# A change to a kernel

A Trainium2 kernel in raw Bass for eight cores. Each change is traced through the code before it is run; then its result is given, and at the end why.

## The reference

~~~python
import jax, jax.numpy as jnp
from jax import lax
import numpy as np
D_MODEL = 2048
BATCH = 4
SEQ = 8192
DEPTH = 1
DEC_BATCH = 1
DEC_SEQ = 16384
PAST_LEN = 128
GRID_W = 64
NA_KH = 8
NA_KW = 16
H_A = 16
DH_A = 64
D_A = H_A * DH_A
H_B = 16
DH_B = 64
D_B = H_B * DH_B
CHUNK = 128
D_MIX = D_A + D_B
D_IN_MIX = 3 * D_A + 2 * D_B
D_FF = 5632
EPS = 1e-6
kernel_name = "hymba_natten_gmlp_macaron_encoder"
def rmsnorm(x, g):
    x32 = x.astype(jnp.float32)
    y = x32 * lax.rsqrt(jnp.mean(x32 * x32, axis=-1, keepdims=True) + EPS)
    return (y * g.astype(jnp.float32)).astype(x.dtype)
def swiglu(h, w_in, w_out):
    gate, up = jnp.split(h @ w_in, 2, axis=-1)
    return (jax.nn.silu(gate) * up) @ w_out
def neighbourhood_attention(q, k, v, rpb):
    b, t, h, dh = q.shape
    rows = t // GRID_W
    kh = min(NA_KH, rows)
    qg = q.reshape(b, rows, GRID_W, h, dh)
    kg = k.reshape(b, rows, GRID_W, h, dh)
    vg = v.reshape(b, rows, GRID_W, h, dh)
    r = jnp.arange(rows)
    row_start = jnp.clip(r - kh // 2, 0, rows - kh)
    key_rows = row_start[:, None] + jnp.arange(kh)[None, :]
    k_blk = jnp.take(kg, key_rows, axis=1)
    v_blk = jnp.take(vg, key_rows, axis=1)
    c = jnp.arange(GRID_W)
    col_start = jnp.clip(c - NA_KW // 2, 0, GRID_W - NA_KW)
    col_off = c[None, :] - c[:, None]
    col_valid = (c[None, :] >= col_start[:, None]) & (c[None, :] < col_start[:, None] + NA_KW)
    row_off = key_rows - r[:, None]
    ri = (row_off + NA_KH - 1)[:, None, :, None]
    ci = (jnp.clip(col_off, -(NA_KW - 1), NA_KW - 1) + NA_KW - 1)[None, :, None, :]
    bias = rpb[:, ri, ci].astype(jnp.float32)
    bias = jnp.where(col_valid[None, :, None, :], bias, -jnp.inf)
    scale = dh ** -0.5
    s = jnp.einsum('brqhd,brkwhd->bhrqkw', qg, k_blk).astype(jnp.float32) * scale + bias
    p = jax.nn.softmax(s.reshape(b, h, rows, GRID_W, kh * GRID_W), axis=-1)
    p = p.reshape(b, h, rows, GRID_W, kh, GRID_W).astype(v.dtype)
    o = jnp.einsum('bhrqkw,brkwhd->brqhd', p, v_blk)
    return o.reshape(b, t, h * dh)
def spatial_gating(u, g, gate_norm, w_s, b_s):
    b, t, _ = u.shape
    g = rmsnorm(g, gate_norm)
    gc = g.reshape(b, t // CHUNK, CHUNK, H_B, DH_B)
    mixed = jnp.einsum('hpq,bcqhd->bcphd', w_s, gc) + b_s.T[None, None, :, :, None]
    return u * mixed.reshape(b, t, D_B)
def encoder_layer(x, ffn1_norm, ffn1_w_in, ffn1_w_out, mix_norm, w_in_mix, q_norm, k_norm,
                  attn_rpb, gate_norm, w_spatial, b_spatial, out_norm_a, out_norm_b, w_out_mix,
                  ffn2_norm, ffn2_w_in, ffn2_w_out, final_norm):
    b, t, _ = x.shape
    x = x + 0.5 * swiglu(rmsnorm(x, ffn1_norm), ffn1_w_in, ffn1_w_out)
    h = rmsnorm(x, mix_norm)
    z = h @ w_in_mix
    q, k, v, u, g = jnp.split(z, [D_A, 2 * D_A, 3 * D_A, 3 * D_A + D_B], axis=-1)
    q = rmsnorm(q.reshape(b, t, H_A, DH_A), q_norm)
    k = rmsnorm(k.reshape(b, t, H_A, DH_A), k_norm)
    v = v.reshape(b, t, H_A, DH_A)
    a = neighbourhood_attention(q, k, v, attn_rpb)
    sg = spatial_gating(jax.nn.gelu(u, approximate=False), jax.nn.gelu(g, approximate=False),
                        gate_norm, w_spatial, b_spatial)
    o = jnp.concatenate([rmsnorm(a, out_norm_a), rmsnorm(sg, out_norm_b)], axis=-1) @ w_out_mix
    x = x + o
    x = x + 0.5 * swiglu(rmsnorm(x, ffn2_norm), ffn2_w_in, ffn2_w_out)
    return rmsnorm(x, final_norm)
def setup_inputs(seed: int = 0) -> dict:
    key = jax.random.key(seed)
    ks = jax.random.split(key, 22)
    f32 = jnp.float32
    def nrm(k, shape, scale):
        return jax.random.normal(k, shape, f32) * scale
    def gain(k, shape):
        return 1.0 + 0.05 * jax.random.normal(k, shape, f32)
    return {
        "x_prompt": nrm(ks[0], (BATCH, SEQ, D_MODEL), 1.0),
        "x_sample": nrm(ks[1], (DEC_BATCH, DEC_SEQ, D_MODEL), 1.0),
        "ffn1_norm": gain(ks[2], (DEPTH, D_MODEL)),
        "ffn1_w_in": nrm(ks[3], (DEPTH, D_MODEL, 2 * D_FF), D_MODEL ** -0.5),
        "ffn1_w_out": nrm(ks[4], (DEPTH, D_FF, D_MODEL), D_FF ** -0.5),
        "mix_norm": gain(ks[5], (DEPTH, D_MODEL)),
        "w_in_mix": nrm(ks[6], (DEPTH, D_MODEL, D_IN_MIX), D_MODEL ** -0.5),
        "q_norm": gain(ks[7], (DEPTH, DH_A)),
        "k_norm": gain(ks[8], (DEPTH, DH_A)),
        "attn_rpb": nrm(ks[9], (DEPTH, H_A, 2 * NA_KH - 1, 2 * NA_KW - 1), 0.1),
        "gate_norm": gain(ks[10], (DEPTH, D_B)),
        "w_spatial": nrm(ks[11], (DEPTH, H_B, CHUNK, CHUNK), CHUNK ** -0.5),
        "b_spatial": gain(ks[12], (DEPTH, H_B, CHUNK)),
        "out_norm_a": gain(ks[13], (DEPTH, D_A)),
        "out_norm_b": gain(ks[14], (DEPTH, D_B)),
        "w_out_mix": nrm(ks[15], (DEPTH, D_MIX, D_MODEL), D_MIX ** -0.5),
        "ffn2_norm": gain(ks[16], (DEPTH, D_MODEL)),
        "ffn2_w_in": nrm(ks[17], (DEPTH, D_MODEL, 2 * D_FF), D_MODEL ** -0.5),
        "ffn2_w_out": nrm(ks[18], (DEPTH, D_FF, D_MODEL), D_FF ** -0.5),
        "final_norm": gain(ks[19], (DEPTH, D_MODEL)),
    }
def reference(x_prompt, x_sample, ffn1_norm, ffn1_w_in, ffn1_w_out, mix_norm, w_in_mix, q_norm,
              k_norm, attn_rpb, gate_norm, w_spatial, b_spatial, out_norm_a, out_norm_b, w_out_mix,
              ffn2_norm, ffn2_w_in, ffn2_w_out, final_norm):
    def run(x):
        for l in range(DEPTH):
            x = encoder_layer(x, ffn1_norm[l], ffn1_w_in[l], ffn1_w_out[l], mix_norm[l], w_in_mix[l],
                              q_norm[l], k_norm[l], attn_rpb[l], gate_norm[l], w_spatial[l],
                              b_spatial[l], out_norm_a[l], out_norm_b[l], w_out_mix[l],
                              ffn2_norm[l], ffn2_w_in[l], ffn2_w_out[l], final_norm[l])
        return x
    y_prompt = run(x_prompt)
    y_sample = run(x_sample)
    return (y_prompt, y_sample)
~~~

## The kernel

This version passes the check below. Parts that the changes do not touch are left out, as marked.

~~~python
import numpy as np
import concourse.bass as bass
import concourse.mybir as mybir
from concourse.bass_utils import run_bass_kernel_spmd
F32 = mybir.dt.float32
BF16 = mybir.dt.bfloat16
AF = mybir.ActivationFunctionType
ALU = mybir.AluOpType
D = 2048
C = 16
DFF = 5632
HC = 44
T = 512
HT = 448
NEG = -30000.0
EPS = 1e-6
NCORES = 8
# ... lines 18 to 24 left out
class Res:
    __slots__ = ("w", "r", "name")
    def __init__(self, name=""):
        self.w = None
        self.r = {}
        self.name = name
class Sched:
    NDMA = 24
# ... lines 33 to 37 left out
        self.cnt = {}
# ... lines 39 to 48 left out
        self.last = {}
        self.n_inst = 0
        self.n_wait = 0
    def _new_sem(self, e):
        self.semgen[e] += 1
        self.sem[e] = self.nc.alloc_semaphore(f"s_{e}_{self.semgen[e]}")
        self.cnt[e] = 0
# ... lines 56 to 78 left out
    def op(self, e, fn, reads=(), writes=()):
        self._deps(e, reads, writes)
        inst = fn(self.eng[e])
        if self.cnt[e] >= self.SEM_MAX:
            self._new_sem(e)
        self.cnt[e] += 1
        inst.then_inc(self.sem[e], 1)
        tok = Tok(e, self.sem[e], self.cnt[e], (e, self.semgen[e]))
        for r in reads:
            r.r[e] = tok
        for w in writes:
            w.w = tok
            w.r = {}
        self.last[e] = tok
        self.n_inst += 1
        return tok
    def dma(self, q, out, in_, reads=(), writes=(), after=None):
        self._deps(q, reads, writes)
        if after is not None:
            self._wait(q, after)
        lo, hi = (0, 8) if q == "sp" else (8, self.NDMA)
        i = self.dma_rr_q.get(q, lo)
        self.dma_rr_q[q] = lo + (i + 1 - lo) % (hi - lo)
        key = ("dma", i)
        if self.dma_cnt[i] > 0:
            self._wait(q, Tok("dma", self.dma_sems[i], self.dma_cnt[i] * 16, key))
        inst = self.eng[q].dma_start(out=out, in_=in_)
        self.dma_cnt[i] += 1
        inst.then_inc(self.dma_sems[i], 16)
        tok = Tok("dma", self.dma_sems[i], self.dma_cnt[i] * 16, key)
        for r in reads:
            r.r[key] = tok
        for w in writes:
            w.w = tok
            w.r = {}
        self.n_inst += 1
        return tok
    def all_tokens(self):
        toks = list(self.last.values())
        for i in range(self.NDMA):
            if self.dma_cnt[i] > 0:
                toks.append(Tok("dma", self.dma_sems[i], self.dma_cnt[i] * 16, ("dma", i)))
# ... lines 121 to 127 left out
                self._wait(e, t)
    def finish(self):
        toks = self.all_tokens()
# ... lines 131 to 137 stand in the diff
    def dram_in(name, shape, dt=F32):
        return nc.dram_tensor(name, list(shape), dt, kind="ExternalInput").ap()
    def dram_scr(name, shape, dt):
        return nc.dram_tensor(name, list(shape), dt, kind="Internal").ap()
# ... lines 142 to 144 left out
    w1o = dram_in("w1o", [16, 128, 5632])
    wfm = dram_in("wfm", [24, 128, 2048])
    wtm = dram_in("wtm", [4, 128, 8192])
# ... lines 148 to 179 stand in the diff
    pad_res = Res()
    def arena(name, nbytes):
        return nc.sbuf_tensor(name, [128, nbytes // 4], F32).__enter__()
    def view(ar, off, dt, shape):
        n = 1
        for s_ in shape:
            n *= s_
        if dt == F32:
            ap = ar[:, off // 4: off // 4 + n]
        else:
            ap = ar[:, off // 4: off // 4 + n // 2].bitcast(BF16)
        if len(shape) == 2:
            ap = ap.rearrange("p (a b) -> p a b", a=shape[0], b=shape[1])
        elif len(shape) == 3:
            ap = ap.rearrange("p (a b c) -> p a b c", a=shape[0], b=shape[1], c=shape[2])
# ... lines 195 to 202 stand in the diff
        ps_rr[pool] += 1
        return psum[b], ps_res[b]
    CONST = arena("const", 18 * 1024)
    XA = arena("xa", 32768)
# ... lines 207 to 215 stand in the diff
            n = 1
            for s_ in shape:
                n *= s_
            nb = (n * (4 if dt == F32 else 2) + 31) // 32 * 32
            ap = view(ar, off[0], dt, shape)
            off[0] += nb
            assert off[0] <= size, off[0]
            return ap
        return alloc
    calloc = allocator(CONST, 18 * 1024)
# ... lines 226 to 243 stand in the diff
    GU = view(HIDA, 0, BF16, [8, T])
# ... lines 245 to 255 stand in the diff
        n = (nbytes + 4095) // 4096
        if gpos[0] + n > NG:
# ... lines 258 to 262 left out
    def ring_load(src, dst, key, n):
        ap, rs = ring_get(2 * n)
        if first[0]:
            S.dma("pool", ap, src, writes=rs)
            S.dma("sp", dst, ap, reads=rs, writes=[wr(key)])
# ... lines 268 to 274 stand in the diff
    ACC_res = Res()
    RSTD = malloc(F32, [T])
    RSTD_res = Res()
    STMP = [malloc(F32, [T]) for _ in range(2)]
    STMP_res = [Res() for _ in range(2)]
    SGN = malloc(BF16, [8, T])
    SGN_res = Res()
    SSQ = malloc(F32, [8])
# ... lines 283 to 311 stand in the diff
            if i < NT:
                S.dma("pool", X[:, 4 * g:4 * g + 4, :].rearrange("p a b -> p (a b)"),
                      xin[i][:, g * 4 * T:(g + 1) * 4 * T], writes=X_res[4 * g:4 * g + 4])
            else:
                S.dma("pool", X[:, 4 * g:4 * g + 4, 0:HT],
                      xh[:, g * 4 * HT:(g + 1) * 4 * HT].rearrange("p (a b) -> p a b", a=4, b=HT),
                      writes=X_res[4 * g:4 * g + 4])
# ... lines 319 to 326 stand in the diff
    S.op("dve", lambda e: e.memset(blockones[0:64, 0:64], 1.0), writes=[const_res])
    S.op("dve", lambda e: e.memset(blockones[64:128, 64:128], 1.0), writes=[const_res])
    S.op("dve", lambda e: e.tensor_scalar(out=gv[:, 80:81], in0=gv[:, 80:81], scalar1=0.125, scalar2=None,
# ... lines 330 to 338 left out
    S.op("dve", lambda e: e.tensor_tensor(out=ggbO, in0=ht, in1=hm[:, 1024:2048], op=ALU.mult),
         reads=[seg[0], seg[1]], writes=[const_res])
    S.op("dve", lambda e: e.tensor_copy(out=wsT.rearrange("p a b -> p (a b)"), in_=hw),
# ... lines 342 to 349 stand in the diff
                         tbl[4 * h4:4 * h4 + 4].rearrange("h p f -> p h f"), ("tbl", h4)))
    for m in range(16):
        deferred.append((wmo_s[m], wmo[m], ("wmo", m)))
# ... lines 353 to 362 left out
    def norm_stat(c, x_ap, xr):
        w = x_ap.shape[-1]
        if c == 0:
            S.op("act", lambda e: e.activation(out=ACC[:, 0:w], in_=x_ap, func=AF.Square), reads=xr, writes=[ACC_res])
        else:
            sq, sr = SQ[c % 2], SQ_res[c % 2]
# ... lines 369 to 383 stand in the diff
                                                     in1=RSTD[:, 0:w], op0=ALU.mult, op1=ALU.mult),
             reads=xr + [RSTD_res, const_res], writes=ores)
    def norm_finish(xs, xres, gcol0, outs, ores, Dn):
# ... lines 387 to 389 left out
    def fm_norm(xs, xres, gcol0, outs, ores, Dn, stats_done=False):
        if not stats_done:
            for c in range(len(xs)):
# ... lines 393 to 399 stand in the diff
                    deferred_tail.pop(0)()
            slot, sres = ring_load([w1i, w2i][f][j], win_s[f][j], ("win", f, j), 4096)
            sv = slot.rearrange("p (gu kc col) -> p gu kc col", gu=2, kc=16, col=128)
            psg, prg = ps_get()
# ... lines 404 to 408 left out
            for kc in range(16):
                S.op("pe", lambda e, kc=kc: e.matmul(psu[:, 0:W], sv[:, 1, kc, :], H[:, kc, 0:W],
# ... lines 411 to 429 stand in the diff
            norm_stat(m, Xc[m][:, 0:W], [X_res[m]])
    def stage_a(i):
        halo = i == NT
        W = HT if halo else T
# ... lines 434 to 440 stand in the diff
                      reads=X_res[4 * g:4 * g + 4], writes=[x1_res[i][g]])
        fm_norm([x[:, 0:W] for x in Xc], XR, 16, [H[:, c, 0:W] for c in range(C)], [[r] for r in H_res], D, stats_done=True)
        if not halo:
            load_x(i + 1)
        nxt = [Xc[c][:, 0:WN] for c in range(C)]
# ... lines 446 to 461 left out
        for idx in range(24):
# ... lines 463 to 476 left out
            else:
                sq, sr = SQ[c % 2], SQ_res[c % 2]
                S.op("act", lambda e: e.activation(out=sq[:, 0:W], in_=ps[:, 0:W], func=AF.Square), reads=[pr], writes=[sr])
                if chain:
                    qk_chain(*chain.pop(0))
                chain.append((ps, pr, sq, sr, kd, c))
# ... lines 483 to 489 stand in the diff
            S.dma("pool", k_s[:, :, 0:256], KN[:, :, 0:256], reads=[seg[2]], writes=[kv_res[0]])
            S.dma("pool", k_s[:, :, NT * T + 256:NT * T + HT], KN[:, :, 256:HT], reads=[seg[2], pad_res],
# ... lines 492 to 500 left out
        for blk in range(4):
            M = min(128, W - blk * 128)
            vt, vr = VTOK[blk % 2], VTOK_res[blk % 2]
            for t in range(2):
                ps, pr = ps_get()
                for kc in range(16):
# ... lines 507 to 516 stand in the diff
            if not halo:
                t0 = 256 + i * T + blk * 128
                gran = 2 * i + 1 + blk // 2
# ... lines 520 to 526 stand in the diff
            return
        svs, srs = tm_weights(2)
        def g_proj(blk):
            pss = []
            for t in range(2):
                ps, pr = ps_get()
# ... lines 533 to 583 left out
        def tail(i=i):
            norm_finish(sg_x, sg_r, 72, [SGN[:, c, :] for c in range(8)], [[SGN_res]] * 8, 1024)
# ... lines 586 to 722 stand in the diff
        for b in range(8):
            G = grow0 + 8 * i + b
            st, ln = seq_of_row(G)
            rs = min(max(G - 4, st), st + ln - 8)
            for j in range(8):
                for a in range(2):
                    Gk = grow0 + 8 * i + 2 * j + a - 4
                    if rs <= Gk < rs + 8:
                        m[a, i, j, b] = 1.0
    full = np.repeat(m[:, None], 64, axis=1).reshape(128, NT * 64)
    return np.ascontiguousarray(full)
def fm_tiles(xt):
# ... lines 735 to 741 stand in the diff
    if grow0 - 4 >= 0:
        halo[0:256] = x_all[t0 - 256:t0]
    if grow0 + 8 * NT + 3 <= nrows_total:
# ... lines 745 to 751 stand in the diff
def prep_weights(ffn1_norm, ffn1_w_in, ffn1_w_out, mix_norm, w_in_mix, q_norm, k_norm, attn_rpb, gate_norm,
                 w_spatial, b_spatial, out_norm_a, out_norm_b, w_out_mix, ffn2_norm, ffn2_w_in, ffn2_w_out, final_norm):
# ... lines 754 to 762 left out
    gv = np.concatenate([
        fm(ffn1_norm[0], 16), fm(mix_norm[0], 16), fm(ffn2_norm[0], 16), fm(final_norm[0], 16),
        fm(out_norm_a[0], 8), fm(out_norm_b[0], 8),
        np.tile(np.asarray(q_norm[0], f32), 2)[:, None], np.tile(np.asarray(k_norm[0], f32), 2)[:, None]], axis=1)
    ggb = np.broadcast_to(np.asarray(gate_norm[0], f32), (128, 1024))
    wsT = np.asarray(w_spatial[0], f32).transpose(2, 0, 1).reshape(128, 16 * 128)
    bs = np.asarray(b_spatial[0], f32)
    bsT = np.repeat(bs.reshape(8, 2, 128), 64, axis=1).transpose(1, 0, 2).reshape(128, 8 * 128)
    wm = w_in_mix[0]
    return dict(
# ... lines 773 to 775 left out
        wmo=cols(w_out_mix[0], 128), w2i=win(ffn2_w_in[0]), w2o=cols(ffn2_w_out[0], 128),
        tbl=bias_table(np.asarray(attn_rpb[0], f32)),
# ... lines 778 to 786 stand in the diff
        return (-1000, 8)
    if G < 512:
# ... lines 789 to 795 left out
    consts = host_consts()
# ... lines 797 to 804 left out
~~~

## The check

Each version is built for the chip and then run in the instruction-level simulator with its race detector on. The run must end, and the outputs must be finite and agree with the reference within bounds. A version can fail by a data race, a semaphore race, a deadlock, NaN or inf, wrong values, a read of memory that it has not written, or a refusal by the build. The simulator fills memory that was never written with NaN and refuses most reads of bytes that still belong to an earlier tile. The race detector takes semaphore waits and drains, with what follows from them, as order. Queue order serves between TensorE's matmuls and transposes, except in the row-tile case below; on another engine it does not order a compute instruction's write after an earlier compute instruction's read, whatever the distance. It also counts as data races, when nothing orders them, two engines on one PSUM bank and 32-partition quadrant, reads included; two matmuls from different row tiles of one tiling mode into one bank and quadrant; and two Pool instructions in which different Q7 cores both read or both write the same 16 partitions, the cores being counted from each operand's start partition. A wait on an engine's compute instruction covers its earlier compute instructions. Most reads of SBUF or PSUM bytes last written under another tensor's name are refused, padding included.

## Change 1, to the kernel above

~~~diff
--- before.py
+++ after.py
@@ -131,7 +131,7 @@
         for t in toks:
             if t.kind != "sp":
                 self._wait("sp", t)
-def build_program(NT):
+def build_program(NT, tops, bots):
     nc = bass.Bass("TRN2", target_bir_lowering=False)
     S = Sched(nc)
     NTOK_EXT = NT * T + 512
@@ -148,32 +148,32 @@
     wmo = dram_in("wmo", [16, 128, 2048])
     w2i = dram_in("w2i", [HC, 128, 4096])
     w2o = dram_in("w2o", [16, 128, 5632])
-    tbl = dram_in("tbl", [16, 128, 1408])
+    tbl = dram_in("tbl", [16, 128, 1600])
     gv_d = dram_in("gv", [128, 82])
     ggb_d = dram_in("ggb", [128, 1024])
     hmask_d = dram_in("hmask", [128, 2048])
     wsT_d = dram_in("wsT", [128, 16 * 128])
     bsT_d = dram_in("bsT", [128, 8 * 128])
     wmask_d = dram_in("wmask", [128, NT * 64])
-    ident_d = dram_in("ident", [128, 128])
     y = nc.dram_tensor("y", [NT, 128, C * T], F32, kind="ExternalOutput").ap()
     win_s = [dram_scr(f"win_s{f}", [HC, 128, 4096], BF16) for f in range(2)]
     wout_s = [dram_scr(f"wout_s{f}", [16, 128, 5632], BF16) for f in range(2)]
     wfm_s = dram_scr("wfm_s", [24, 128, 2048], BF16)
     wtm_s = dram_scr("wtm_s", [4, 128, 8192], BF16)
     wmo_s = dram_scr("wmo_s", [16, 128, 2048], BF16)
-    tbl_s = dram_scr("tbl_s", [16, 128, 1408], BF16)
+    tbl_s = dram_scr("tbl_s", [16, 128, 1600], BF16)
     x1_s = dram_scr("x1_s", [NT, 128, C * T], F32)
-    q_s = dram_scr("q_s", [NT, 128, 8 * T], BF16)
+    q_s = dram_scr("q_s", [NT, 128, 16, T], BF16)
     sg_s = dram_scr("sg_s", [NT, 128, 8 * T], BF16)
     k_s = dram_scr("k_s", [128, 8, NTOK_EXT], BF16)
-    v_s = dram_scr("v_s", [NTOK_EXT, 1024], BF16)
+    v_s = dram_scr("v_s", [NTOK_EXT, 2048], BF16)
     wres = {}
     def wr(key):
         if key not in wres:
             wres[key] = Res()
         return wres[key]
     x1_res = [[Res() for _ in range(4)] for _ in range(NT)]
+    qz_res = [Res() for _ in range(NT)]
     q_res = [Res() for _ in range(NT)]
     sg_res = [Res() for _ in range(NT)]
     kv_res = [Res() for _ in range(2 * NT + 2)]
@@ -195,8 +195,8 @@
         return ap
     psum = [nc.psum_tensor(f"ps{i}", [128, 512], F32).__enter__()[:, :] for i in range(8)]
     ps_res = [Res(f"ps{i}") for i in range(8)]
-    ps_rr = {"all": 0, "s": 0, "o": 0}
-    PS_POOLS = {"all": list(range(8)), "s": [0, 1, 2, 3, 4], "o": [5, 6, 7]}
+    PS_POOLS = {"all": list(range(8)), "m": [0, 1, 7], "s": [2, 3, 4], "o": [5, 6]}
+    ps_rr = {k: 0 for k in PS_POOLS}
     def ps_get(pool="all"):
         lst = PS_POOLS[pool]
         b = lst[ps_rr[pool] % len(lst)]
@@ -207,9 +207,9 @@
     HA = arena("ha", 16384)
     HB = arena("hb", 16384)
     HIDA = arena("hida", 45056)
-    NG = 12
+    NG = 11
     WRA = arena("wra", NG * 4096)
-    MISC = arena("misc", 33 * 1024)
+    MISC = arena("misc", 37 * 1024)
     def allocator(ar, size):
         off = [0]
         def alloc(dt, shape):
@@ -226,18 +226,17 @@
     onesf = calloc(F32, [128])
     blockones = calloc(F32, [128])
     gv = calloc(F32, [82])
-    ggbE = calloc(F32, [1024])
-    ggbO = calloc(F32, [1024])
-    wsT = calloc(BF16, [16, 128])
-    bsT = calloc(F32, [8, 128])
+    ggb2 = calloc(F32, [2048])
+    ggbE, ggbO = ggb2[:, 0:1024], ggb2[:, 1024:2048]
+    wb2 = calloc(F32, [2048])
+    wsT = view(wb2, 0, BF16, [16, 128])
+    bsT = view(wb2, 4096, F32, [8, 128])
     epsb = calloc(F32, [1])
-    identb = calloc(BF16, [128])
     const_res = Res("const")
     X = view(XA, 0, F32, [C, T])
     X_res = [Res(f"x{c}") for c in range(C)]
     Hb = [view(HA, 0, BF16, [C, T]), view(HB, 0, BF16, [C, T])]
     Hb_res = [[Res() for c in range(C)] for _ in range(2)]
-    AT = view(HA, 0, F32, [8, T])
     XR = [[r] for r in X_res]
     HID = view(HIDA, 0, BF16, [HC, T])
     seg = [Res(f"seg{i}") for i in range(6)]
@@ -245,11 +244,6 @@
     QN = view(HIDA, 8192, BF16, [8, T])
     KN = view(HIDA, 16384, BF16, [8, T])
     SG = view(HIDA, 24576, F32, [8, T])
-    Q = view(HIDA, 0, BF16, [8, T])
-    K = view(HIDA, 8192, BF16, [8, 2 * T])
-    V = view(HIDA, 24576, BF16, [8, 1024])
-    AN = view(HIDA, 0, BF16, [8, T])
-    QH = [view(HIDA, 40960 + k * 1024, BF16, [T]) for k in range(4)]
     gran_res = [Res(f"ring{i}") for i in range(NG)]
     gpos = [0]
     def ring_get(nbytes):
@@ -268,7 +262,7 @@
         else:
             S.dma("sp", ap, dst, reads=[wr(key)], writes=rs)
         return ap, rs
-    malloc = allocator(MISC, 33 * 1024)
+    malloc = allocator(MISC, 37 * 1024)
     SQ = [malloc(F32, [T]) for _ in range(2)]
     SQ_res = [Res() for _ in range(2)]
     ACC = malloc(F32, [T])
@@ -283,29 +277,44 @@
     SSQ_res = Res()
     WM = [malloc(F32, [64]) for _ in range(2)]
     WM_res = [Res() for _ in range(2)]
-    tail_a = malloc(F32, [3072])
-    valloc_a = allocator(tail_a, 12288)
+    tail_a = malloc(F32, [4096])
+    valloc_a = allocator(tail_a, 16384)
     GG = valloc_a(F32, [1024])
     GG_res = Res()
     GNE = valloc_a(BF16, [1024])
     GNO = valloc_a(BF16, [1024])
     GN_res = Res()
     JUNK, JUNK_res = GNE, GN_res
-    VTOK = [valloc_a(BF16, [1024]) for _ in range(2)]
+    VTOK = [valloc_a(BF16, [8, 4, 64]) for _ in range(2)]
     VTOK_res = [Res() for _ in range(2)]
     GTMP = STMP[0].rearrange("p (a b) -> p a b", a=4, b=128)
     GTMP_res = STMP_res[0]
-    valloc_b = allocator(tail_a, 12288)
-    PT = [valloc_b(BF16, [T]) for _ in range(5)]
-    PT_res = [Res() for _ in range(5)]
+    valloc_b = allocator(tail_a, 16384)
+    S32 = [valloc_b(F32, [T]) for _ in range(2)]
+    S32_res = [Res() for _ in range(2)]
+    PT = [valloc_b(BF16, [T]) for _ in range(4)]
+    PT_res = [Res() for _ in range(4)]
+    RSC = valloc_b(F32, [T])
+    RSC_res = Res()
     RDEN = valloc_b(F32, [T])
     RDEN_res = Res()
-    RSC, RSC_res = STMP[1], STMP_res[1]
+    A32 = valloc_b(F32, [T])
+    A32_res = Res()
+    ACCA = valloc_b(F32, [T])
+    ACCA_res = Res()
     halloc = allocator(HB, 16384)
-    VH = [halloc(BF16, [8, 128]) for k in range(4)]
-    VH_res = [Res() for _ in range(4)]
-    BT = [halloc(BF16, [1408]) for _ in range(2)]
-    BT_res = [Res() for _ in range(2)]
+    KP = [halloc(BF16, [2 * T]) for _ in range(2)]
+    KP_res = [Res() for _ in range(2)]
+    VP = [halloc(BF16, [8, 128]) for _ in range(3)]
+    VP_res = [Res() for _ in range(3)]
+    QP = [halloc(BF16, [T]) for _ in range(3)]
+    QP_res = [Res() for _ in range(3)]
+    RSTDA = halloc(F32, [T])
+    RSTDA_res = Res()
+    AN = ggb2.bitcast(BF16).rearrange("p (a b) -> p a b", a=8, b=T)
+    AN_res = [Res() for _ in range(8)]
+    TP = [wb2[:, k * 512:(k + 1) * 512].bitcast(BF16) for k in range(4)]
+    TP_res = [Res() for _ in range(4)]
     Xc = [X[:, c, :] for c in range(C)]
     def load_x(i):
         for g in range(4):
@@ -319,8 +328,6 @@
     load_x(0)
     S.dma("sp", gv, gv_d, writes=[const_res])
     S.dma("sp", bsT.rearrange("p a b -> p (a b)"), bsT_d, writes=[const_res])
-    S.dma("sp", STMP[0][:, 0:128], ident_d, writes=[STMP_res[0]])
-    S.op("dve", lambda e: e.tensor_copy(out=identb, in_=STMP[0][:, 0:128]), reads=[STMP_res[0]], writes=[const_res])
     S.op("dve", lambda e: e.memset(onesf, 1.0), writes=[const_res])
     S.op("dve", lambda e: e.memset(epsb, EPS), writes=[const_res])
     S.op("dve", lambda e: e.memset(blockones, 0.0), writes=[const_res])
@@ -342,8 +349,14 @@
          reads=[seg[3]], writes=[const_res])
     S.op("dve", lambda e: e.memset(SGN, 0.0), writes=[SGN_res])
     S.dma("sp", k_s[:, :, NT * T + HT:NTOK_EXT], SGN[:, :, 0:64], reads=[SGN_res], writes=[pad_res])
-    S.dma("sp", v_s[NT * T + HT:NTOK_EXT, :], SGN[0:64, 0:2, :].rearrange("p a b -> p (a b)"), reads=[SGN_res],
+    S.dma("sp", v_s[NT * T + HT:NTOK_EXT, :], SGN[0:64, 0:4, :].rearrange("p a b -> p (a b)"), reads=[SGN_res],
           writes=[pad_res])
+    for i in range(NT):
+        for o in range(2):
+            S.dma("sp", q_s[i][64 - 64 * o:128 - 64 * o, o::2, :], SGN[64 - 64 * o:128 - 64 * o], reads=[SGN_res],
+                  writes=[qz_res[i]])
+    for k in range(2):
+        S.op("dve", lambda e, k=k: e.memset(VTOK[k], 1.0), writes=[VTOK_res[k]])
     deferred = []
     for h4 in range(4):
         deferred.append((tbl_s[4 * h4:4 * h4 + 4].rearrange("h p f -> p h f"),
@@ -369,15 +382,17 @@
             S.op("act", lambda e: e.activation(out=sq[:, 0:w], in_=x_ap, func=AF.Square), reads=xr, writes=[sr])
             S.op("dve", lambda e: e.tensor_tensor(out=ACC[:, 0:w], in0=ACC[:, 0:w], in1=sq[:, 0:w], op=ALU.add),
                  reads=[sr, ACC_res], writes=[ACC_res])
-    def norm_rstd(w, Dn):
-        ps, pr = ps_get()
-        S.op("pe", lambda e: e.matmul(ps[:, 0:w], onesf, ACC[:, 0:w], start=True, stop=True),
-             reads=[ACC_res, const_res], writes=[pr])
-        S.op("act", lambda e: e.activation(out=RSTD[:, 0:w], in_=ps[:, 0:w], func=AF.Ln, bias=epsb[:, 0:1],
+    def norm_rstd(w, Dn, acc=None, rstd=None, pool="all"):
+        ps, pr = ps_get(pool)
+        a, ar = acc or (ACC, ACC_res)
+        r, rr = rstd or (RSTD, RSTD_res)
+        S.op("pe", lambda e: e.matmul(ps[:, 0:w], onesf, a[:, 0:w], start=True, stop=True),
+             reads=[ar, const_res], writes=[pr])
+        S.op("act", lambda e: e.activation(out=r[:, 0:w], in_=ps[:, 0:w], func=AF.Ln, bias=epsb[:, 0:1],
                                            scale=1.0 / Dn),
-             reads=[pr, const_res], writes=[RSTD_res])
-        S.op("act", lambda e: e.activation(out=RSTD[:, 0:w], in_=RSTD[:, 0:w], func=AF.Exp, scale=-0.5),
-             reads=[RSTD_res], writes=[RSTD_res])
+             reads=[pr, const_res], writes=[rr])
+        S.op("act", lambda e: e.activation(out=r[:, 0:w], in_=r[:, 0:w], func=AF.Exp, scale=-0.5),
+             reads=[rr], writes=[rr])
     def norm_apply(c, x_ap, xr, gcol0, out, ores):
         w = x_ap.shape[-1]
         S.op("dve", lambda e: e.scalar_tensor_tensor(out=out, in0=x_ap, scalar=gv[:, gcol0 + c:gcol0 + c + 1],
@@ -393,7 +408,7 @@
                 norm_stat(c, xs[c], xres[c])
         norm_finish(xs, xres, gcol0, outs, ores, Dn)
     deferred_tail = []
-    def ffn(f, H, H_res, W, pace):
+    def ffn_in(f, H, H_res, W, pace, rstd=None):
         for j in range(HC):
             if j == 4:
                 while deferred_tail:
@@ -411,19 +426,33 @@
                                                      start=(kc == 0), stop=(kc == 15)),
                      reads=sres + [H_res[kc]], writes=[pru])
             st, sr = STMP[j % 2], STMP_res[j % 2]
-            S.op("act", lambda e: e.activation(out=st[:, 0:W], in_=psg[:, 0:W], func=AF.Silu), reads=[prg], writes=[sr])
+            if rstd is None:
+                S.op("act", lambda e: e.activation(out=st[:, 0:W], in_=psg[:, 0:W], func=AF.Silu), reads=[prg], writes=[sr])
+            else:
+                if j == 0:
+                    rstd()
+                S.op("dve", lambda e: e.tensor_tensor(out=st, in0=psg, in1=RSTD, op=ALU.mult),
+                     reads=[prg, RSTD_res], writes=[sr])
+                S.op("act", lambda e: e.activation(out=st, in_=st, func=AF.Silu), reads=[sr], writes=[sr])
+                S.op("dve", lambda e: e.tensor_tensor(out=st, in0=st, in1=RSTD, op=ALU.mult),
+                     reads=[sr, RSTD_res], writes=[sr])
             tok = S.op("dve", lambda e: e.tensor_tensor(out=HID[:, j, 0:W], in0=st[:, 0:W], in1=psu[:, 0:W], op=ALU.mult),
                        reads=[sr, pru], writes=[seg[j // 8]])
             if pace and j % 5 == 4:
                 conv_step(tok)
+    def ffn_out(f, W, side=None, every=7):
+        n = 0
         for m in range(16):
             slot, sres = ring_load([w1o, w2o][f][m], wout_s[f][m], ("wout", f, m), 5632)
             sv = slot.rearrange("p (j col) -> p j col", j=44, col=128)
-            ps, pr = ps_get()
+            ps, pr = ps_get("all" if side is None else "m")
             for j in range(HC):
                 S.op("pe", lambda e, j=j: e.matmul(ps[:, 0:W], sv[:, j, :], HID[:, j, 0:W], start=(j == 0),
                                                    stop=(j == HC - 1)),
                      reads=sres + [seg[j // 8]], writes=[pr])
+                n += 1
+                if side is not None and n % every == 0:
+                    next(side, None)
             S.op("dve", lambda e: e.scalar_tensor_tensor(out=Xc[m][:, 0:W], in0=ps[:, 0:W], scalar=0.5,
                                                          in1=Xc[m][:, 0:W], op0=ALU.mult, op1=ALU.add),
                  reads=[pr, X_res[m]], writes=[X_res[m]])
@@ -434,7 +463,8 @@
         H, H_res = Hb[i % 2], Hb_res[i % 2]
         HN, HN_res = Hb[(i + 1) % 2], Hb_res[(i + 1) % 2]
         WN = HT if i + 1 == NT else T
-        ffn(0, H, H_res, W, 1 <= i < NT)
+        ffn_in(0, H, H_res, W, 1 <= i < NT)
+        ffn_out(0, W)
         if not halo:
             for g in range(4):
                 S.dma("pool", x1_s[i][:, g * 4 * T:(g + 1) * 4 * T], X[:, 4 * g:4 * g + 4, :].rearrange("p a b -> p (a b)"),
@@ -483,7 +513,9 @@
         while chain:
             qk_chain(*chain.pop(0))
         if not halo:
-            S.dma("pool", q_s[i], QN.rearrange("p a b -> p (a b)"), reads=[seg[1]], writes=[q_res[i]])
+            for o in range(2):
+                S.dma("pool", q_s[i][64 * o:64 * o + 64, o::2, :], QN[64 * o:64 * o + 64], reads=[seg[1], qz_res[i]],
+                      writes=[q_res[i]])
             t0 = 256 + i * T
             S.dma("pool", k_s[:, :, t0:t0 + T], KN, reads=[seg[2]], writes=[kv_res[2 * i + 1], kv_res[2 * i + 2]])
         else:
@@ -507,10 +539,12 @@
                     S.op("pe", lambda e, kc=kc: e.matmul(ps[0:M], H[:, kc, blk * 128:blk * 128 + M], svs[t][:, kc, :],
                                                          start=(kc == 0), stop=(kc == 15)),
                          reads=srs[t] + [H_res[kc]], writes=[pr])
+                vdst = vt[0:M, 4 * t:4 * t + 4, 0:4:3, :]
+                vsrc = ps[0:M].rearrange("p (a b d) -> p a b d", a=4, b=2, d=64)
                 if t == 0:
-                    S.op("act", lambda e: e.activation(out=vt[0:M, 0:512], in_=ps[0:M], func=AF.Copy), reads=[pr], writes=[vr])
+                    S.op("act", lambda e: e.activation(out=vdst, in_=vsrc, func=AF.Copy), reads=[pr], writes=[vr])
                 else:
-                    S.op("dve", lambda e: e.tensor_copy(out=vt[0:M, 512:1024], in_=ps[0:M]), reads=[pr], writes=[vr])
+                    S.op("dve", lambda e: e.tensor_copy(out=vdst, in_=vsrc), reads=[pr], writes=[vr])
                 if not halo:
                     for c in (4 * blk + 2 * t, 4 * blk + 2 * t + 1):
                         norm_stat(c, nxt[c], XR[c])
@@ -520,7 +554,7 @@
             else:
                 t0 = blk * 128 if blk < 2 else NT * T + blk * 128
                 gran = 0 if blk < 2 else 2 * NT + 1
-            S.dma("pool", v_s[t0:t0 + M, :], vt[0:M, :], reads=[vr, pad_res], writes=[kv_res[gran]])
+            S.dma("pool", v_s[t0:t0 + M, :], vt[0:M].rearrange("p a b d -> p (a b d)"), reads=[vr, pad_res], writes=[kv_res[gran]])
         if halo:
             while conv["k"] < len(deferred):
                 conv_step(None)
@@ -586,137 +620,213 @@
             S.dma("pool", sg_s[i], SGN.rearrange("p a b -> p (a b)"), reads=[SGN_res], writes=[sg_res[i]])
         deferred_tail.append(tail)
     H, H_res = Hb[0], Hb_res[0]
-    Hc = [H[:, c, :] for c in range(C)]
-    HR = [[r] for r in H_res]
-    def stage_b_loads(i):
-        S.dma("pool", Q.rearrange("p a b -> p (a b)"), q_s[i], reads=[q_res[i]], writes=[seg[0]])
-        S.dma("pool", K, k_s[:, :, i * T:i * T + 2 * T], reads=kv_res[2 * i:2 * i + 4] + [pad_res], writes=[seg[1], seg[2]])
-        S.dma("pool", V, v_s[i * T:i * T + 2 * T, :].rearrange("(j p) f -> p j f", p=128),
-              reads=kv_res[2 * i:2 * i + 4] + [pad_res], writes=[seg[3], seg[4]])
-        S.dma("pool", WM[i % 2], wmask_d[:, i * 64:(i + 1) * 64], writes=[WM_res[i % 2]])
-        S.dma("pool", SGN.rearrange("p a b -> p (a b)"), sg_s[i], reads=[sg_res[i]], writes=[SGN_res])
-    QH_res = [Res() for _ in range(4)]
-    def head_prep(i, h):
-        c_ = h // 2
-        po_ = (h % 2) * 64
-        S.dma("pool", BT[h % 2], tbl_s[h], reads=[wr(("tbl", h // 4))], writes=[BT_res[h % 2]])
-        vk_ = (h % 2) + 2 * ((h // 2) % 2)
-        S.op("act", lambda e: e.activation(out=VH[vk_][:, :, po_:po_ + 64], in_=V[:, :, h * 64:(h + 1) * 64], func=AF.Copy),
-             reads=[seg[3], seg[4]], writes=[VH_res[vk_]])
-        S.op("act", lambda e: e.activation(out=QH[vk_][po_:po_ + 64, :], in_=Q[po_:po_ + 64, c_, :], func=AF.Copy),
-             reads=[seg[0]], writes=[QH_res[vk_]])
-    def attn_prologue(i):
-        for k in range(4):
-            S.op("dve", lambda e, k=k: e.memset(QH[k], 0.0), reads=[seg[5]], writes=[QH_res[k], seg[5]])
-        head_prep(i, 0)
-    def stage_b(i):
+    INNER = [[(3, 0, 8)], [(4, 1, 8), (7, 7, 8)], [(5, 3, 8), (6, 5, 8)], [(2, 0, 6), (0, 0, 2)], [(1, 0, 4)]]
+    TOP = [[(3, 0, 8)], [(4, 0, 8)], [(5, 0, 8)], [(2, 0, 6), (0, 0, 2)], [(1, 0, 4), (6, 5, 8), (7, 7, 8)]]
+    BOT = [[(3, 0, 8)], [(2, 0, 8)], [(4, 1, 8), (7, 7, 8)], [(5, 3, 8), (6, 5, 8)], [(0, 0, 2), (1, 0, 4)]]
+    cnt = {"s": 0}
+    def head_loads(i, h):
+        edge = i in tops or i in bots
+        kv = kv_res[2 * i:2 * i + 4] + [pad_res]
+        c = h // 2
+        if h == 0 and edge:
+            S.dma("pool", WM[i % 2], wmask_d[:, i * 64:(i + 1) * 64], writes=[WM_res[i % 2]])
+        if h % 2 == 0:
+            S.dma("pool", KP[c % 2], k_s[:, c, i * T:i * T + 2 * T], reads=kv, writes=[KP_res[c % 2]])
+        S.dma("pool", QP[h % 3], q_s[i][:, h, :], reads=[q_res[i], qz_res[i]], writes=[QP_res[h % 3]])
+        n = 1024 if edge else 576
+        S.dma("pool", TP[h % 4][:, 0:n], tbl_s[h][:, 1600 - n:1600] if edge else tbl_s[h][:, 0:n],
+              reads=[wr(("tbl", h // 4))], writes=[TP_res[h % 4]])
+        S.dma("pool", VP[h % 3], v_s[i * T:i * T + 2 * T, h * 128:(h + 1) * 128].rearrange("(j p) f -> p j f", p=128),
+              reads=kv, writes=[VP_res[h % 3]])
+    def attn(i):
+        edge = i in tops or i in bots
+        banks = TOP if i in tops else BOT if i in bots else INNER
+        e_off = 11 if edge else 7
         wm, wmr = WM[i % 2], WM_res[i % 2]
-        for g in range(4):
-            S.dma("pool", X[:, 4 * g:4 * g + 4, :].rearrange("p a b -> p (a b)"), x1_s[i][:, g * 4 * T:(g + 1) * 4 * T],
-                  reads=[x1_res[i][g]], writes=X_res[4 * g:4 * g + 4])
         pending = []
-        n = 0
         for h in range(16):
-            c = h // 2
-            po = (h % 2) * 64
-            qo = 64 - po
-            bt, btr = BT[h % 2], BT_res[h % 2]
-            vk = (h % 2) + 2 * ((h // 2) % 2)
-            vh, vhr = VH[vk], VH_res[vk]
-            qh, qhr = QH[vk], QH_res[vk]
-            if h + 1 < 16:
-                head_prep(i, h + 1)
+            c, o = h // 2, h % 2
+            po, qo = o * 64, 64 - o * 64
+            kp, kr = KP[c % 2], KP_res[c % 2]
+            vp, vr = VP[h % 3], VP_res[h % 3]
+            qp, qr = QP[h % 3], QP_res[h % 3]
+            tp, tr = TP[h % 4], TP_res[h % 4]
+            if h + 2 < 16:
+                head_loads(i, h + 2)
             hs = {}
-            for j in range(8):
+            for bi, bank in enumerate(banks):
                 pss, prs = ps_get("s")
-                e0 = 14 - 2 * j
-                S.op("pe", lambda e: e.matmul(pss, identb, bt[:, e0 * 64:(e0 + 8) * 64], start=True, stop=False),
-                     reads=[btr, const_res], writes=[prs])
-                S.op("pe", lambda e: e.matmul(pss, K[:, c, j * 128:(j + 1) * 128], qh, start=False, stop=True),
-                     reads=[qhr, seg[1], seg[2], seg[5]], writes=[prs])
-                pt, ptr = PT[n % 5], PT_res[n % 5]
-                S.op("act", lambda e: e.activation(out=pt, in_=pss, func=AF.Exp), reads=[prs], writes=[ptr])
-                S.op("dve", lambda e: e.tensor_tensor(
-                    out=pt.rearrange("p (a b) -> p a b", a=8, b=64), in0=pt.rearrange("p (a b) -> p a b", a=8, b=64),
-                    in1=wm[:, j * 8:(j + 1) * 8].unsqueeze(2).broadcast_to([128, 8, 64]), op=ALU.mult),
-                    reads=[ptr, wmr], writes=[ptr])
-                def pv(c=c, po=po, qo=qo, j=j, pt=pt, ptr=ptr, hs=hs, vh=vh, vhr=vhr):
-                    if j == 0:
+                k = cnt["s"]
+                cnt["s"] += 1
+                s32, sr = S32[k % 2], S32_res[k % 2]
+                pt, pr = PT[k % 4], PT_res[k % 4]
+                offs, off = [], 0
+                for (j, lo, hi) in bank:
+                    n = (hi - lo) * 64
+                    offs.append((j, lo, hi, off, n))
+                    S.op("pe", lambda e, j=j, lo=lo, hi=hi, off=off, n=n: e.matmul(
+                        pss[:, off:off + n], kp[:, j * 128:(j + 1) * 128], qp[:, lo * 64:hi * 64], start=True, stop=True),
+                        reads=[kr, qr], writes=[prs])
+                    off += n
+                for (j, lo, hi, o_, n) in offs:
+                    e0 = (lo + e_off - 2 * j) * 64
+                    S.op("dve", lambda e, o_=o_, n=n, e0=e0: e.tensor_tensor(
+                        out=s32[:, o_:o_ + n], in0=pss[:, o_:o_ + n], in1=tp[:, e0:e0 + n], op=ALU.add),
+                        reads=[prs, tr], writes=[sr])
+                S.op("act", lambda e, off=off: e.activation(out=pt[:, 0:off], in_=s32[:, 0:off], func=AF.Exp),
+                     reads=[sr], writes=[pr])
+                if edge:
+                    for (j, lo, hi, o_, n) in offs:
+                        S.op("dve", lambda e, j=j, lo=lo, hi=hi, o_=o_, n=n: e.tensor_tensor(
+                            out=pt[:, o_:o_ + n].rearrange("p (a b) -> p a b", a=hi - lo, b=64),
+                            in0=pt[:, o_:o_ + n].rearrange("p (a b) -> p a b", a=hi - lo, b=64),
+                            in1=wm[:, j * 8 + lo:j * 8 + hi].unsqueeze(2).broadcast_to([128, hi - lo, 64]), op=ALU.mult),
+                            reads=[pr, wmr], writes=[pr])
+                def pv(offs=offs, pt=pt, pr=pr, hs=hs, vp=vp, vr=vr, bi=bi, last=bi == len(banks) - 1, c=c, o=o, po=po, qo=qo):
+                    if bi == 0:
                         hs["o"] = ps_get("o")
                     pso, pro = hs["o"]
-                    S.op("pe", lambda e: e.matmul(pso, vh[:, j, :], pt, start=(j == 0), stop=(j == 7)),
-                         reads=[ptr, vhr], writes=[pro])
-                    if j == 7:
+                    for q_, (j, lo, hi, o_, n) in enumerate(offs):
+                        S.op("pe", lambda e, j=j, lo=lo, hi=hi, o_=o_, n=n, q_=q_: e.matmul(
+                            pso[:, lo * 64:hi * 64], vp[:, j, :], pt[:, o_:o_ + n], start=(bi == 0 and q_ == 0),
+                            stop=(last and q_ == len(offs) - 1)), reads=[pr, vr], writes=[pro])
+                    if last:
                         S.op("act", lambda e: e.activation(out=RSC[qo:qo + 64, :], in_=pso[qo:qo + 64, :], func=AF.Ln),
                              reads=[pro], writes=[RSC_res])
                         S.op("act", lambda e: e.activation(out=RDEN[po:po + 64, :], in_=RSC[qo:qo + 64, :], func=AF.Exp,
-                                                           scale=-1.0),
-                             reads=[RSC_res], writes=[RDEN_res])
-                        S.op("dve", lambda e: e.tensor_tensor(out=AT[po:po + 64, c, :], in0=pso[po:po + 64, :],
+                                                           scale=-1.0), reads=[RSC_res], writes=[RDEN_res])
+                        S.op("dve", lambda e: e.tensor_tensor(out=A32[po:po + 64, :], in0=pso[po:po + 64, :],
                                                               in1=RDEN[po:po + 64, :], op=ALU.mult),
-                             reads=[pro, RDEN_res], writes=[H_res[2 * c], H_res[2 * c + 1]])
-                        if po == 64:
-                            norm_stat(c, AT[:, c, :], [H_res[2 * c], H_res[2 * c + 1]])
+                             reads=[pro, RDEN_res], writes=[A32_res])
+                        if o == 1:
+                            S.op("dve", lambda e: e.tensor_scalar(out=AN[:, c, :], in0=A32, scalar1=gv[:, 64 + c:65 + c],
+                                                                  scalar2=None, op0=ALU.mult),
+                                 reads=[A32_res, const_res], writes=[AN_res[c]])
+                            if c == 0:
+                                S.op("act", lambda e: e.activation(out=ACCA, in_=A32, func=AF.Square),
+                                     reads=[A32_res], writes=[ACCA_res])
+                            else:
+                                sq, sqr = SQ[c % 2], SQ_res[c % 2]
+                                S.op("act", lambda e: e.activation(out=sq, in_=A32, func=AF.Square),
+                                     reads=[A32_res], writes=[sqr])
+                                S.op("dve", lambda e: e.tensor_tensor(out=ACCA, in0=ACCA, in1=sq, op=ALU.add),
+                                     reads=[sqr, ACCA_res], writes=[ACCA_res])
                 pending.append(pv)
-                if len(pending) > 3:
+                if len(pending) > 2:
                     pending.pop(0)()
-                n += 1
+                yield
         while pending:
             pending.pop(0)()
-        fm_norm([AT[:, c, :] for c in range(8)], [[H_res[2 * c], H_res[2 * c + 1]] for c in range(8)], 64,
-                [AN[:, c, :] for c in range(8)], [[seg[0]]] * 8, 1024, stats_done=True)
-        for m in range(16):
+            yield
+        yield
+        yield
+        norm_rstd(T, 1024, (ACCA, ACCA_res), (RSTDA, RSTDA_res), "s")
+    def final_rstd():
+        norm_rstd(T, D)
+    def final_apply(i, m):
+        norm_apply(m, Xc[m], XR[m], 48, Xc[m], XR[m])
+        S.dma("pool", y[i][:, m * T:(m + 1) * T], Xc[m], reads=XR[m])
+    def load_x1(i, m):
+        S.dma("pool", Xc[m], x1_s[i][:, m * T:(m + 1) * T], reads=[x1_res[i][m // 4]], writes=XR[m])
+    def stage_b(i):
+        pss = {}
+        def wout_mm(m):
             slot, sres = ring_load(None, wmo_s[m], ("wmo", m), 2048)
             sv = slot.rearrange("p (kc col) -> p kc col", kc=16, col=128)
-            ps, pr = ps_get()
-            for kc in range(16):
-                rhs = AN[:, kc, :] if kc < 8 else SGN[:, kc - 8, :]
-                rres = seg[0] if kc < 8 else SGN_res
-                S.op("pe", lambda e, kc=kc, rhs=rhs: e.matmul(ps, sv[:, kc, :], rhs, start=(kc == 0), stop=(kc == 15)),
-                     reads=sres + [rres], writes=[pr])
-            S.op("dve", lambda e: e.tensor_tensor(out=Xc[m], in0=ps, in1=Xc[m], op=ALU.add),
-                 reads=[pr, X_res[m]], writes=[X_res[m]])
+            psb, prb = ps_get()
+            psa, pra = ps_get()
+            for kc in range(8):
+                S.op("pe", lambda e, kc=kc: e.matmul(psb, sv[:, 8 + kc, :], SGN[:, kc, :], start=(kc == 0), stop=(kc == 7)),
+                     reads=sres + [SGN_res], writes=[prb])
+            for kc in range(8):
+                S.op("pe", lambda e, kc=kc: e.matmul(psa, sv[:, kc, :], AN[:, kc, :], start=(kc == 0), stop=(kc == 7)),
+                     reads=sres + [AN_res[kc]], writes=[pra])
+            pss[m] = (psa, pra, psb, prb)
+        def wout_evac(m):
+            psa, pra, psb, prb = pss.pop(m)
+            st, sr = STMP[m % 2], STMP_res[m % 2]
+            S.op("dve", lambda e: e.tensor_tensor(out=st, in0=psa, in1=RSTDA, op=ALU.mult),
+                 reads=[pra, RSTDA_res], writes=[sr])
+            S.op("dve", lambda e: e.tensor_tensor(out=st, in0=psb, in1=st, op=ALU.add), reads=[prb, sr], writes=[sr])
+            S.op("dve", lambda e: e.tensor_tensor(out=Xc[m], in0=st, in1=Xc[m], op=ALU.add),
+                 reads=[sr, X_res[m]], writes=[X_res[m]])
+            S.op("act", lambda e: e.activation(out=H[:, m, :], in_=Xc[m], func=AF.Copy, scale=gv[:, 32 + m:33 + m]),
+                 reads=[X_res[m], const_res], writes=[H_res[m]])
             norm_stat(m, Xc[m], [X_res[m]])
-        fm_norm(Xc, XR, 32, Hc, HR, D, stats_done=True)
-        ffn(1, H, H_res, T, False)
+        wout_mm(0)
+        if i > 0:
+            final_rstd()
+            for m in range(16):
+                final_apply(i - 1, m)
+                load_x1(i, m)
+                if m >= 5 and m % 2 == 1:
+                    k = (m - 5) // 2
+                    wout_mm(k + 1)
+                    wout_evac(k)
+            nxt = 6
+        else:
+            nxt = 0
+            for m in range(16):
+                load_x1(i, m)
+        for m in range(nxt, 16):
+            if m + 1 < 16:
+                wout_mm(m + 1)
+            wout_evac(m)
+        ffn_in(1, H, H_res, T, False, rstd=lambda: norm_rstd(T, D))
         if i + 1 < NT:
-            stage_b_loads(i + 1)
-        fm_norm(Xc, XR, 48, Xc, XR, D, stats_done=True)
-        if i + 1 < NT:
-            attn_prologue(i + 1)
-        for g in range(4):
-            S.dma("pool", y[i][:, g * 4 * T:(g + 1) * 4 * T], X[:, 4 * g:4 * g + 4, :].rearrange("p a b -> p (a b)"),
-                  reads=X_res[4 * g:4 * g + 4])
+            S.dma("pool", SGN.rearrange("p a b -> p (a b)"), sg_s[i + 1], reads=[sg_res[i + 1]], writes=[SGN_res])
+            head_loads(i + 1, 0)
+            head_loads(i + 1, 1)
+            gen = attn(i + 1)
+            ffn_out(1, T, gen)
+            for _ in gen:
+                pass
+        else:
+            ffn_out(1, T)
+    Hc = [H[:, c, :] for c in range(C)]
+    HR = [[r] for r in H_res]
     fm_norm(Xc, XR, 0, Hc, HR, D)
     for i in range(NT + 1):
         stage_a(i)
         first[0] = False
     assert not deferred_tail and conv["k"] == len(deferred)
     S.barrier()
-    for k in range(4):
-        S.op("dve", lambda e, k=k: e.memset(VH[k], 1.0), writes=[VH_res[k]])
-    stage_b_loads(0)
-    attn_prologue(0)
+    S.dma("pool", SGN.rearrange("p a b -> p (a b)"), sg_s[0], reads=[sg_res[0]], writes=[SGN_res])
+    head_loads(0, 0)
+    head_loads(0, 1)
+    for _ in attn(0):
+        pass
     for i in range(NT):
         stage_b(i)
+    final_rstd()
+    for m in range(16):
+        final_apply(NT - 1, m)
     S.finish()
     build_program.stats = (S.n_inst, S.n_wait)
     return nc
 def host_consts():
-    ident = np.eye(128, dtype=np.float32)
     f = np.arange(1024)
     even = ((f // 64) % 2 == 0).astype(np.float32)
     hmask = np.concatenate([np.broadcast_to(even, (128, 1024)), np.broadcast_to(1.0 - even, (128, 1024))], axis=1)
-    return ident, np.ascontiguousarray(hmask)
+    return np.ascontiguousarray(hmask)
 def bias_table(rpb):
-    t = np.full((16, 2, 64, 22, 64), NEG, np.float32)
+    inner = np.full((16, 2, 64, 9, 64), NEG, np.float32)
+    full = np.full((16, 2, 64, 16, 64), NEG, np.float32)
     for kc in range(64):
         for c in range(64):
             cs = min(max(c - 8, 0), 48)
             if cs <= kc < cs + 16:
+                col = rpb[:, :, kc - c + 15]
                 for a in range(2):
-                    t[:, a, kc, 3 + a:18 + a, c] = rpb[:, ::-1, kc - c + 15]
-    return t.reshape(16, 128, 1408)
+                    for e in range(9):
+                        dr = 3 - e + a
+                        if -4 <= dr <= 3:
+                            inner[:, a, kc, e, c] = col[:, dr + 7]
+                    for e in range(16):
+                        dr = 7 - e + a
+                        if -7 <= dr <= 7:
+                            full[:, a, kc, e, c] = col[:, dr + 7]
+    return np.concatenate([inner.reshape(16, 128, 576), full.reshape(16, 128, 1024)], axis=2)
 def window_mask(grow0, NT, seq_of_row):
     m = np.zeros((2, NT, 8, 8), np.float32)
     for i in range(NT):
@@ -735,7 +845,7 @@
     n = xt.shape[0] // T
     return np.ascontiguousarray(xt.reshape(n, T, C, 128).transpose(0, 3, 2, 1)).reshape(n, 128, C * T)
 def make_core_inputs(x_all, NT, grow0, seq_of_row, nrows_total, wts, consts):
-    ident, hmask = consts
+    hmask = consts
     t0 = grow0 * 64
     own = x_all[t0:t0 + NT * T]
     halo = np.zeros((HT, D), np.float32)
@@ -745,7 +855,7 @@
         halo[256:HT] = x_all[t0 + NT * T:t0 + NT * T + HT - 256]
     d = dict(wts)
     d.update(xin=fm_tiles(own), xh=np.ascontiguousarray(halo.reshape(HT, C, 128).transpose(2, 1, 0)).reshape(128, C * HT),
-             ident=ident, hmask=hmask, wmask=window_mask(grow0, NT, seq_of_row))
+             hmask=hmask, wmask=window_mask(grow0, NT, seq_of_row))
     return d
 def unpack_y(yt, NT):
     return yt.reshape(NT, 128, C, T).transpose(0, 3, 2, 1).reshape(NT * T, D)
@@ -778,9 +888,21 @@
         gv=np.ascontiguousarray(gv, f32), ggb=np.ascontiguousarray(ggb, f32), wsT=np.ascontiguousarray(wsT),
         bsT=np.ascontiguousarray(bsT))
 _PROG = {}
+def edge_tiles(NT, cores, seqs):
+    tops, bots = set(), set()
+    for g in cores:
+        for st, ln in seqs:
+            for i in range(NT):
+                if g + 8 * i == st:
+                    tops.add(i)
+                if g + 8 * i + 8 == st + ln:
+                    bots.add(i)
+    assert not tops & bots
+    return tops, bots
+SEQS = [(0, 128), (128, 128), (256, 128), (384, 128), (512, 256)]
 def get_program(NT):
     if NT not in _PROG:
-        _PROG[NT] = build_program(NT)
+        _PROG[NT] = build_program(NT, *edge_tiles(NT, [96 * c for c in range(NCORES)], SEQS))
     return _PROG[NT]
 def _seq_full(G):
     if G < 0 or G >= 768:
~~~

### Trace

1. The hunks, in order.
- `build_program(NT, tops, bots)`: tile sets for edges.
- DRAM: `tbl` and `tbl_s` 1600 wide, `ident` gone, `q_s` [NT,128,16,T], `v_s` 2048 wide, new `qz_res`.
- PSUM pools: "m" [0,1,7], "s" [2,3,4], "o" [5,6], "all" kept.
- Arenas: `NG` 12 to 11, MISC 33 to 37 KiB; `ggb2` and `wb2` become shared blocks.
- `AT`, `Q`, `K`, `V`, `QH` go; `S32`, `PT`, `A32`, `ACCA` live in `tail_a`; `KP`, `VP`, `QP`, `RSTDA` in HB; `AN` on `ggb2`, `TP` on `wb2`.
- Setup: zero halves of `q_s`, ones into `VTOK`.
- `norm_rstd` gains parameters; `ffn` splits into `ffn_in` and `ffn_out` with a side generator.
- Stage A: new `q_s` and `VTOK` layouts.
- Stage B: `attn` generator with block lists, `wout_mm`/`wout_evac`, late RMS scaling.
- Host: tables and `edge_tiles`.

2. Space. The arenas sum to 18432+32768+16384+16384+45056+45056+37888 = 211968 bytes; before, 49152 and 33792 stood for the last two, the same total. CONST: 512+512+352+8192+8192+32 = 17792 of 18432. MISC: 21024+16384 = 37408 of 37888. `valloc_a` is 4096+2048+2048+8192 = 16384, `valloc_b` 4096+4096+4·2048 = 16384, HB 4096+6144+3072+2048 = 15360. All asserts hold.

3. Edge sets with NT=12 and cores at 96c. Starts give tops {0,4,8}, ends give bots {3,7,11}; disjoint. Does TOP cover both a core where the tile is a top and one where it is inner? An inner query b needs key rows b..b+7, so block j needs b in 2j-7..2j+1. A top needs rows 4..11 for b<4. The union is j=4 and j=5 over 0..8, j=2 over 0..6, the rest as inner: TOP has these. BOT extends j=2 to 0..8, which it has. Bank widths are 512 at most (TOP's last: 4+3+1 blocks of 64).

4. Bias index. Inner e = b+7-2j gives dr = 3-e+a, the table's formula, with e within 0..8. Edge e = b+11-2j gives 7-e+a, with e between 1 and 14. The edge slice `1600 - n:1600` starts at 576, where `full` starts. Closed; unmasked inner tiles rely on NEG outside -4..3.

5. Operands and written bytes. `q_s` gets zeros on partitions 64–127 for even heads and 0–63 for odd heads, and `QN` fills the other halves, so all 128 rows exist before `QP` loads. `VTOK` is memset to 1.0, and `vdst` `0:4:3` overwrites slots 0 and 3: an even head reads [v, ones], an odd head [ones, v]. Pad rows of `v_s` come from zeros in `SGN[0:64,0:4,:]`, 2048 wide. `AN` and `TP` reuse bytes after `S.barrier()`, inside the same arena.

6. PSUM. Score matmuls in one "s" bank each have start and stop; disjoint columns, no accumulation, so clearing the bits loses no data, as the Trainium skill's PSUM page says. In `pv` the first block is j=3 over all 512 columns with start, and later blocks add. Evacuations follow `ps_res`. The side pools are disjoint banks.

7. Residual path. `final_rstd()` reads `ACC` from the previous `ffn_out`; `wout_evac(0)` overwrites it only at m=5, with `ACC_res` tracked. Evacuations at m=5,7,...,15 are k=0..5 and matmuls reach 6, so `nxt = 6` fits. `ffn_in` multiplies gate and up by RSTD once each: gate before Silu, the other RSTD after it. Correct algebra.

8. Slot rotation in `attn`. At the head of each trip stands `head_loads(i, h + 2)`. `KP[c % 2]`, `QP[h % 3]` and `TP[h % 4]` are consumed by scores and bias adds, which are emitted at once; those rotations suffice. `VP[h % 3]` is consumed by `pv`, which is delayed: `pending.append(pv)`, then `if len(pending) > 2: pending.pop(0)()`. Is any `pv` still unissued when its slot is loaded again?

9. By hand, inner tile, five banks. Head 0: banks 0,1 queue; bank 2 issues pv 0, bank 3 issues pv 1, bank 4 issues pv 2. The queue holds pv 3 and pv 4 of head 0, bound to `VP[0]`. Head 1 begins with `head_loads(i, 3)`, which writes `VP[3 % 3]` = `VP[0]`. `Sched` makes this DMA wait for the reads already emitted, pv 0 to 2 only. Head 1's bank 0 then emits pv 3 of head 0, which waits for the new load through `VP_res[0]` and reads head 3's values; bank 1 does the same with pv 4. In general (h+2)%3 = (h-1)%3. A middle trip, h=7: head 9 into slot 0 while head 6's last two pvs wait. At h=13 head 15 replaces head 12. At h=14 and 15 nothing is loaded, so heads 13 to 15 are right. Heads 0 to 12 are wrong in each tile. The accesses are ordered by tokens, so this is neither race nor deadlock.

10. What the wrong data does. Heads h-1 and h+2 differ in parity, so [v, ones] meets [ones, v]. For the last two banks the value half accumulates sums of probabilities and the denominator half accumulates probability times another head's v, which is signed. In an inner tile, query row b=0 has key rows 0..7: blocks j=0,1,2 lie in banks 3 and 4, and only j=3 gives a proper denominator share, about a quarter. The denominator is roughly 0.25 + 0.75 · (weighted mean of v). v is near unit variance; about 96 keys with scores of unit spread give some 35 effective samples, so the mean has a spread near 0.17. A value below -0.33 is about two spreads away, a few percent of the elements.

11. `RSC` is then `AF.Ln` of a negative number for those elements, giving NaN; `RDEN` and `A32` follow. `ACCA` takes the square, and the ones matmul in `norm_rstd` spreads it to all of that token's `RSTDA`. `wout_evac` multiplies every output channel by it, so it reaches `X` and `y`. Inner tiles 1, 2, 5 and others are run.

12. Weighing. Spaces, block lists, biases and layouts close. The `VP` reuse is certain on every schedule, being in emission order. The result is at least wrong values; since the corrupted denominators change sign in many elements, NaN is expected to be met rather than only a finite difference. What the simulator returns for Ln of a negative is the remaining doubt between E and F.

Verdict before the run: it produces NaN or inf (chance of passing: 3 in 100).

### Result

The version produced NaN or inf.

~~~text
NonfiniteError: dt.float32@ps5_set+32768:[[512, 64], [1, 512]]_acted has 8 nan elements, 0.0244140625%
~~~

## Trying a fix

Step 9 found it. `ps5` is an even head's `pso`; offset 32768 = 64·512 is its denominator half, read by `AF.Ln`. Eight NaNs, not a multiple of 64, mean denominators differ by partition: wrong `VP` layout. `head_loads` must follow head h-1's last `pv`; HB lacks a fourth slot.

~~~diff
--- before.py
+++ after.py
@@ -652,8 +652,8 @@
             qp, qr = QP[h % 3], QP_res[h % 3]
             tp, tr = TP[h % 4], TP_res[h % 4]
-            if h + 2 < 16:
-                head_loads(i, h + 2)
             hs = {}
             for bi, bank in enumerate(banks):
+                if bi == 2 and h + 2 < 16:
+                    head_loads(i, h + 2)
                 pss, prs = ps_get("s")
                 k = cnt["s"]
~~~

Banks 0 and 1 of head h emit the two remaining `pv` calls of head h-1, so at `bi == 2` the load into its `VP` slot waits for all its reads. Every block list has five banks. The `KP`, `QP` and `TP` slots are free by then too, and the load still precedes head h+2. No space is added. The remaining risk is a fault in the late RMS scaling or the side pools, which the NaN hid. Chance of passing: 88 in 100.

The patched version passed the check.

The run confirms that the later load removes the NaN and that no other fault shows under this check; the patched version was not run on a chip. It cures the fault: `VP` is refilled after head h-1's last `pv` is emitted. The whole of `head_loads`, `KP`, `QP` and `TP` included, now starts two banks later, so some lead over head h+2 is given up. The change otherwise stays whole.

## Why change 1 failed

The rule is that `Sched` orders a load only after reads already emitted; a read emitted later takes the new contents as its own. It comes from `_deps`, called when an operation is emitted, and from the `pending` queue. The body of `_deps` is left out; that it waits for a slot's recorded reads is inferred from what `op` and `dma` record, and the pass of the patched version agrees with it. The earlier kernel was protected by four `VH` slots with only head h + 1 prepared. By the code, a chip would execute the same ordered overwrite and be harmed (not run).

The trace in hindsight. Step 9 decided it, by running the queue by hand, and the patched version bears it out. Step 11 carried it to the activation where the run stopped, and the verdict held.

The result settles the doubt of step 12: the simulator returns NaN there and stops at it. The share of "a few percent" in step 10 was an estimate for query row b=0 of an inner tile, not for a whole activation; the message names no tile, so it does not test that share. The layouts, block lists and late scaling that steps 3 to 7 accepted are borne out by the patched version, which passed; the first run stopped before its outputs could be compared.

To carry over. When a rotated buffer is read by deferred closures, count at each load how many closures of the slot's old owner are still unissued; dependency tracking by emission order protects only reads already emitted.
